# A change to a kernel

A Trainium2 kernel in raw Bass for eight cores. Each change is traced through the code before it is run; then its result is given, and at the end why.

## The inputs

From the reference program:

~~~python
D_MODEL = 2048
BATCH = 4
SEQ = 2048
DEPTH = 1
D_MIX = D_MODEL
ATTN_WIDTH = D_MIX // 2
GMLP_WIDTH = D_MIX - ATTN_WIDTH
ATTN_HEAD_DIM = 128
N_ATTN_HEADS = ATTN_WIDTH // ATTN_HEAD_DIM
DIFF_HALF = ATTN_HEAD_DIM // 2
ROPE_DIM = DIFF_HALF // 4
ROPE_THETA = 500000.0
N_GMLP_HEADS = 8
GMLP_HEAD_DIM = GMLP_WIDTH // N_GMLP_HEADS
CHUNK = 128
Q_BLOCK = 128
QK_WIDTH = N_ATTN_HEADS * 2 * DIFF_HALF
IN_WIDTH = 2 * QK_WIDTH + ATTN_WIDTH + 2 * GMLP_WIDTH
D_FF = 5632
CONV_WIDTH = 3
PLE_DIM = 256
EPS = 1e-6
kernel_name = "hybrid_diffattn_gmlp_convffn_encoder"
def setup_inputs(seed: int = 0) -> dict:
    key = jax.random.key(seed)
    ks = jax.random.split(key, 24)
    f32 = jnp.float32
    nrm = lambda k, shape, s: jax.random.normal(k, shape, f32) * s
    gain = lambda k, shape: 1.0 + 0.05 * jax.random.normal(k, shape, f32)
    L = DEPTH
    x = jax.random.normal(ks[0], (BATCH, SEQ, D_MODEL), f32)
    p = jax.random.normal(ks[1], (DEPTH, BATCH, SEQ, PLE_DIM), f32)
    positions = jnp.broadcast_to(jnp.arange(SEQ, dtype=jnp.int32), (BATCH, SEQ))
    return {
        "x": x,
        "p": p,
        "positions": positions,
        "g_mix": gain(ks[2], (L, D_MODEL)),
        "w_in": nrm(ks[3], (L, D_MODEL, IN_WIDTH), D_MODEL ** -0.5),
        "lambda_q1": nrm(ks[4], (L, DIFF_HALF), 0.1),
        "lambda_k1": nrm(ks[5], (L, DIFF_HALF), 0.1),
        "lambda_q2": nrm(ks[6], (L, DIFF_HALF), 0.1),
        "lambda_k2": nrm(ks[7], (L, DIFF_HALF), 0.1),
        "g_subln": gain(ks[8], (L, ATTN_HEAD_DIM)),
        "gmlp_ln_g": gain(ks[9], (L, GMLP_WIDTH)),
        "gmlp_ln_b": nrm(ks[10], (L, GMLP_WIDTH), 0.02),
        "w_spatial": nrm(ks[11], (L, N_GMLP_HEADS, CHUNK, CHUNK), CHUNK ** -0.5),
        "b_spatial": gain(ks[12], (L, N_GMLP_HEADS, CHUNK)),
        "w_out": nrm(ks[13], (L, D_MIX, D_MODEL), D_MIX ** -0.5),
        "g_ffn": gain(ks[14], (L, D_MODEL)),
        "w_up": nrm(ks[15], (L, D_MODEL, 2 * D_FF), D_MODEL ** -0.5),
        "conv_w": nrm(ks[16], (L, CONV_WIDTH, 2 * D_FF), CONV_WIDTH ** -0.5),
        "conv_b": nrm(ks[17], (L, 2 * D_FF), 0.02),
        "w_down": nrm(ks[18], (L, D_FF, D_MODEL), D_FF ** -0.5),
        "g_ple": gain(ks[19], (L, D_MODEL)),
        "w_ple_gate": nrm(ks[20], (L, D_MODEL, D_MODEL), D_MODEL ** -0.5),
        "w_ple_up": nrm(ks[21], (L, PLE_DIM, D_MODEL), PLE_DIM ** -0.5),
        "g_final": gain(ks[22], (D_MODEL,)),
    }
~~~

## The kernel

This version passes the check below. Parts that the changes do not touch are left out, as marked.

~~~python
import itertools
import math
from contextlib import ExitStack
import numpy as np
import concourse.bass as bass
import concourse.mybir as mybir
from concourse.bass_utils import run_bass_kernel_spmd
F32 = mybir.dt.float32
BF16 = mybir.dt.bfloat16
I32 = mybir.dt.int32
AF = mybir.ActivationFunctionType
ALU = mybir.AluOpType
AX = mybir.AxisListType
D = 2048
S = 2048
NOWN = 1024
DFF = 5632
EPS = 1e-6
TWO_PI = 2.0 * math.pi
NB = 342
BLK = ((0, 342), (342, 342), (684, 342))
NT = 1026
GROUPS = ((0, 15), (15, 15), (30, 14))
OJ = list(range(8, 16)) + list(range(8))
class Sig:
    def __init__(self, sem, known):
        self.sem, self.known, self.n, self.value = sem, known, 0, {}
    def mark(self, key=None, by=1):
        self.n += by
        if key is not None:
            assert key not in self.value, key
            self.value[key] = self.n
        return self.sem, by
    def at(self, key):
        return self.sem, 1 if self.known is None else self.known[key]
def build_nc():
    known = build(None)[1]
    return build(known)[0]
def build(known):
    nc = bass.Bass("TRN2", target_bir_lowering=False, dynamic_dma_scratch_size=4096)
    def din(name, shape, dt=F32):
        return nc.dram_tensor(name, list(shape), dt, kind="ExternalInput").ap()
# ... lines 43 to 65 left out
    y_d = nc.dram_tensor("y", [16, 128, NOWN], F32, kind="ExternalOutput").ap()
    TOTAL = 225000 // 4
    with ExitStack() as es:
        big = es.enter_context(nc.sbuf_tensor("big", [128, TOTAL], F32))
        ps = es.enter_context(nc.psum_tensor("ps", [128, 8, 512], F32))
        sigs = {}
        def sig(name):
            s = Sig(es.enter_context(nc.semaphore(name)), None if known is None else known["sig"][name])
            sigs[name] = s
            return s
        top = [0]
        def carve(nbytes):
            o = top[0]
            top[0] += (nbytes + 31) // 32 * 32
            assert top[0] <= TOTAL * 4, top[0]
            return o
# ... lines 82 to 105 left out
        ZW = carve(6 * 4096)
        ZT = carve(2 * 4128)
        ZR = carve(4128)
        ZRO = carve(4128)
        ZS = carve(3 * 2080)
# ... lines 111 to 122 left out
        ZQ = carve(1376)
# ... lines 124 to 132 left out
        XS = [V(Z4 + i * 4096, F32, 1024) for i in range(4)]
        SQ = [V(Z6 + i * 4096, F32, 1024) for i in range(2)]
        ACC = [V(Z6 + 8192 + i * 4096, F32, 1024) for i in range(2)]
        TC = V(ZT, F32, 1032)
        TS = V(ZT + 4128, F32, 1032)
        rown = V(ZR, F32, 1032)
        roth = V(ZRO, F32, 1024)
        KS = [V(ZS + i * 2080, BF16, 1040) for i in range(3)]
        KB = [V(ZS + i * 1040, BF16, 512) for i in range(6)]
        RT = [V(Z6 + 8256 + i * 2048, F32, 512) for i in range(4)]
        TO = [V(Z4 + i * 4096, F32, 1024) for i in range(2)]
# ... lines 144 to 152 left out
        SPT = [ut[0][:, 0:512], ut[1][:, 0:512]]
# ... lines 154 to 156 left out
        RQ = [V(ZRO + 640, F32, 342), V(ZRO + 2016, F32, 342)]
        ZH = [Z1 + 4104 * j + 2736 for j in range(8)]
        Pb = [V(o, BF16, 2, NB) for o in [ZT + i * 1368 for i in range(6)] + [ZS + 4104] + ZH[0:5]]
        NP = len(Pb)
        XO = V(ZS, F32, 2, NB)
        OO = V(ZS + 2736, F32, NB)
        qz = [V(o, BF16, 2, NB) for o in (ZRO + 2052, carve(1376))]
        RM = V(ZR + 2 * 1368, F32, NB)
        LA = V(ZR, F32, 2, NB)
        S3 = [[V(ZRO + i * 684, BF16, NB) for i in range(3)], [V(o, BF16, NB) for o in (ZH[5], ZH[5] + 684, ZH[6])]]
        RS = V(ZH[7], F32, NB)
        hsq = V(ZQ, F32, NB)
        h = V(Z1, F32, 16, NT)
        ZE = Z1 + 65664
# ... lines 171 to 179 left out
        hac3 = ta[0]
# ... lines 181 to 185 left out
        sqc = [V(ZT + i * 4128, F32, 512) for i in range(2)]
        def b3(ap):
            return ap[:, 0:3 * NB].rearrange("p (a b) -> p a b", a=3)
        def h2(j):
            return h[:, j, 0:1024].rearrange("p (a b) -> p a b", a=2)
        WK, WV, WKR, WQ, WO, WFF = 0, 6, 14, 32, 40, 88
# ... lines 192 to 199 left out
        for g, (p0, n) in enumerate(GROUPS):
            stages += [("up", p) for p in range(p0 + (1 if g else 0), p0 + n)]
            if g < 2:
                stages.append(("up", GROUPS[g + 1][0]))
            stages.append(("down", g))
        WUP, WDN = {}, {}
        for kind, p in stages:
# ... lines 207 to 213 left out
        WG = len(wsrc)
        wsrc += [wg_d[t] for t in range(16)]
        NWT = len(wsrc)
        MID = (0, 6, 1, 2, 7, 3, 4, 8, 5, 0, 9, 6, 1, 10, 2, 7, 11, 3, 4, 12, 8, 5, 0, 9, 6)
        def wslot(n):
            if n < 60:
                return n % 6
            if n < 85:
                return MID[n - 60]
            return (n - 84) % 6 if n < WG + 6 else n - WG
        WOFF = [ZW + i * 4096 for i in range(6)] + [Z3 + i * 4096 for i in range(8)] + [Z4 + 20480 + i * 4096 for i in range(2)]
        def wt(n, a=16, b=128):
            return V(WOFF[wslot(n)], BF16, a, b)
        w_in = [sig("weight_slot%d" % i) for i in range(16)]
        w_done = {}
        x_in = [sig("x_slot%d" % i) for i in range(4)]
        c_in = {n: sig("const_" + n) for n in ("gcols", "invf", "lamv", "gsub", "lncols", "cw", "wsT", "bias", "pT", "wpu")}
        pos_in = sig("positions")
        kb_out = [sig("k_piece%d_moved" % i) for i in range(6)]
        ks_out = [sig("q_piece%d_moved" % i) for i in range(3)]
        h_in = [sig("residual%d" % i) for i in range(8)]
        hh_in = [sig("residual_halo%d" % i) for i in range(2)]
        y_out = [sig("y_stored%d" % i) for i in range(4)]
        pe_k = sig("pe_keys_and_norms")
        pe_v = sig("pe_values")
        pe_g = sig("pe_gating_and_queries")
        pe_s = sig("pe_scores")
        pe_o = sig("pe_attention_sums")
        pe_w = sig("pe_output_projection")
        pe_u = sig("pe_up")
        pe_d = sig("pe_down")
        pe_p = sig("pe_gate")
        a_x = sig("act_x")
        a_t = sig("act_tables")
        a_g = sig("act_gating")
        a_e = sig("act_exp")
        a_n = sig("act_attention_norms")
        a_h = sig("act_residual")
        a_f = sig("act_ffn")
        a_p = sig("act_gate")
        d_c = sig("dve_constants")
        d_x = sig("dve_x_and_keys")
        d_t = sig("dve_tables")
        d_g = sig("dve_gating_and_queries")
        d_n = sig("dve_attention")
        d_m = sig("dve_mixing")
        d_h = sig("dve_residual")
        d_f = sig("dve_ffn")
        d_p = sig("dve_gate")
        p_x = sig("pool_x")
        p_f = sig("pool_ffn")
        def used(n, s, key):
            w_done[n] = (s, key)
        XB = ((xgb, 0, roth, 8), (xgb, 1, roth, 12), (xga, 0, rown, 0), (xga, 1, rown, 4))
        x_src = [xo_d[bk, i] for bk in range(2) for i in range(8)] + [xa_d[bk, i] for bk in range(2) for i in range(8)]
        x_src += [xh_d[i] for i in range(2)]
        MORE = {0: (0, 1, 2, 3), 2: (4,), 3: (5,), 4: (6,), 5: (7,)}
        SQN = [(b, i) for b in range(4) for i in range(1, 8)]
        VBANK = (6, 7, 0, 1, 2, 3)
        TB = ((0, 1, 2), (3, 4, 5))
        units = [(b, hh) for b in range(3) for hh in range(8)]
        TABLE = ["pos", "ang"] + [s + str(i) for i in range(2) for s in "ABCDEFGH"]
        side = [("halo", 0), ("halo", 1)] + [(s, 0) for s in TABLE] + [("norm", 0)] + [(s, 1) for s in TABLE]
        def side_steps(n):
            a = sum(1 + (i + 1) % 2 for i in range(n))
            return side[a:] if n == 31 else side[a:a + 1 + (n + 1) % 2]
        def rope_pieces(dst, src, which, c, x0, n):
            d0 = 64 * c + 48 + 8 * which
            return dst[d0:d0 + 8, :, x0:x0 + n], src[64 * c:64 * c + 64, 0:n]
        def rest_pieces(j):
            out = []
            for ch in range(16):
                a0, a1 = max(128 * j, 48 * ch), min(128 * j + 128, 48 * ch + 48)
                if a0 < a1:
                    out.append((64 * (ch % 2) + a0 - 48 * ch, ch // 2, a0 - 128 * j, a1 - a0))
            return out
        def vbank_before(n, b):
            return max((m for m in range(n) if VBANK[m % 6] == b), default=None)
        FILL = (2, 2) + (0,) * 9 + (2, 2, 2, 2, 2, 2, 1, 2, 1, 0, 0, 2, 2, 2, 1, 1, 1, 1, 1, 1, 0)
        NSTEP = 16 * 24
        LAG = 2
# ... lines 295 to 306 left out
        for k in range(NSTEP + LAG):
            ready += [(b, j) for half in range(2) for b, j, n in fills.get((k, half), ()) if n == 15]
            if k < NSTEP and k % 16 in (2, 12) and ready:
                flush[k] = ready.pop(0)
        flush_end = ready + [(b, j) for r in rest for b, j, n in r if n == 15]
        def obank(b, j):
            return 7 if b == 0 or j < 14 else j - 14
        DB = ((6, 7), (0, 1), (2, 3), (4, 5))
# ... lines 315 to 320 left out
        GB = ((0, 384), (384, 384), (768, 256))
        def tensor_program(pe):
            def mm(out, lhsT, rhs, start, stop):
                return pe.matmul(out, lhsT=lhsT, rhs=rhs, start=start, stop=stop)
            def weight(n):
                pe.wait_ge(*w_in[wslot(n)].at(n))
# ... lines 327 to 340 left out
            def norm_sums(key, acc, n, tiles, b):
                mm(ps[:, b, 0:n], onesf, acc[:, 0:n], True, True).then_inc(*pe_k.mark(("row", key)))
                for t in range(tiles):
                    m = mm(ps[:, b + 1, t:t + 1], acc[:, t * 128:(t + 1) * 128], onesf[:, 0:1], True, True)
                m.then_inc(*pe_k.mark(("col", key)))
# ... lines 346 to 357 left out
            def value_bank(n):
                b = VBANK[n % 6]
                m = vbank_before(n, b)
                if m is not None:
                    pe.wait_ge(*a_x.at(("v", m)))
                elif b < 6:
                    pe.wait_ge(*d_x.at(("rest", b + 2, 3)))
                else:
                    pe.wait_ge(*d_x.at(("col", 3)))
                return b
            def value_mm(n, b, kc, half):
                i = n % 16
                xg, t = (xgb, i) if i < 8 else (xga, i - 8)
                return mm(ps[:, b, :], xg[:, kc, t * 128:(t + 1) * 128], wt(WV + 4 * half + kc // 4, 4, 512)[:, kc % 4, :], kc == 0, kc == 15)
            def value_side(n):
                if ("norm", 0) in side_steps(n):
                    pe.wait_ge(*d_x.at(("rest", 7, 3)))
                    pe.wait_ge(*d_x.at("halo_fold"))
                    norm_sums("halo", ACC[1], 2, 1, 4)
# ... lines 377 to 416 left out
            def own_tile(w, t, name):
                weight(w)
                for bi, (x0, n) in enumerate(BLK):
                    for kc in range(16):
                        m = mm(ps[:, TB[t % 2][bi], 0:n], wt(w)[:, kc, :], xga[:, kc, x0:x0 + n], kc == 0, kc == 15)
                m.then_inc(*pe_g.mark((name, t)))
                used(w, pe_g, (name, t))
# ... lines 424 to 464 left out
            def split_sum(weights, i, bank):
                for n in range(3):
                    m = mm(ps[:, bank, 0:NB], weights, S3[i][n], n == 0, n == 2)
                return m
# ... lines 469 to 482 left out
            def weighted(k):
# ... lines 484 to 492 left out
                if kt % 8 == 7:
# ... lines 494 to 497 left out
                    for w in range(16):
                        g = w % 4
                        m = mm(ps[32 * g:32 * g + 32, 6, 0:NB], onesb[:, 0:32], Pb[(k - 7 + w // 2) % NP][:, w % 2, :],
                               kt == 7 and w < 4, kt == 15 and w >= 12)
                    m.then_inc(*pe_o.mark(("sum", k // 8)))
            bank7 = [(a_g, ("v", 17))]
            def spatial(n):
                grp, hh = n // 8, n % 8
                pe.wait_ge(*bank7[0][0].at(bank7[0][1]))
                if n == 0:
                    pe.wait_ge(*d_g.at(("vn", 8)))
                for i in range(4):
                    m = mm(ps[:, 7, i * 128:(i + 1) * 128], gel[:, 4 * grp + i, hh * 128:(hh + 1) * 128], wsTb[:, hh, :], True, True)
                m.then_inc(*pe_o.mark(("sp", n)))
                bank7[0] = (d_m, ("sp", n))
            def spatial_halo():
                pe.wait_ge(*bank7[0][0].at(bank7[0][1]))
                for hh in range(8):
                    m = mm(ps[:, 7, 2 * hh:2 * hh + 2], gel[:, 8, hh * 128:(hh + 1) * 128], wsTb[:, hh, 0:2], True, True)
                m.then_inc(*pe_o.mark("sp_halo"))
                bank7[0] = (d_m, "sp_halo")
            def sub_norm(u):
                pe.wait_ge(*bank7[0][0].at(bank7[0][1]))
                pe.wait_ge(*d_n.at(("sq3", u)))
                split_sum(onesb, 1, 7).then_inc(*pe_o.mark(("sub", u)))
                bank7[0] = (d_n, ("rm", u))
            def row_sum(u, c):
                if c == 0:
                    pe.wait_ge(*d_n.at(("s3", u)))
                else:
                    pe.wait_ge(*a_n.at(("ln", u, 0)))
                split_sum(selw[c], 0, 6).then_inc(*pe_o.mark(("row", u, c)))
# ... lines 530 to 665 left out
            def norm_sum(bk, again, b):
                c0, n = GB[bk]
                mm(ps[:, b, 0:n], onesf, hac3[:, c0:c0 + n], True, True).then_inc(*pe_p.mark(("ss", bk, again)))
            for bk, (c0, n) in enumerate(GB):
                for j in range(16):
# ... lines 671 to 676 left out
                    else:
                        pe.wait_ge(*d_p.at(("a", g - 4)))
                    if g == 3:
                        pe.wait_ge(*d_p.at(("rstd", 0, 0)))
                    for kc in range(16):
                        if g == 0:
                            pe.wait_ge(*a_f.at(("xp", kc)))
                        m = mm(ps[:, ga, 0:n], wt(WG + j)[:, kc, :], xp[:, kc, c0:c0 + n], kc == 0, kc == 15)
                    m.then_inc(*pe_p.mark(("g", g)))
                    if g == 0:
                        pe.wait_ge(*d_f.at("sums"))
                        norm_sum(0, 0, 6)
                        norm_sum(1, 0, 7)
                        norm_sum(2, 0, 5)
                    if g >= 4:
                        pe.wait_ge(*d_p.at(("b", g - 4)))
                    if j == 3 and bk > 0:
                        pe.wait_ge(*d_p.at(("sum", bk - 1, 15)))
                        norm_sum(bk - 1, 1, 7)
                        pe.wait_ge(*d_p.at(("rstd", bk - 1, 1)))
                    if g == 0:
                        pe.wait_ge(*c_in["pT"].at(0))
                        pe.wait_ge(*c_in["wpu"].at(0))
                    elif g == 2:
                        pe.wait_ge(*d_p.at(("rstd", 2, 0)))
                    elif g == 3:
                        pe.wait_ge(*d_p.at(("rstd", 1, 0)))
                    for kc in range(2):
                        m = mm(ps[:, pb, 0:n], wpu[:, kc, j * 128:(j + 1) * 128], pTb[:, kc, c0:c0 + n], kc == 0, kc == 1)
                    m.then_inc(*pe_p.mark(("p", g)))
            c0, n = GB[2]
            pe.wait_ge(*d_p.at(("a", 44)))
            pe.wait_ge(*d_p.at(("sum", 2, 14)))
            mm(ps[:, 0, 0:n], onesf, hac3[:, c0:c0 + n], True, False)
            pe.wait_ge(*a_p.at(("sq", 47)))
            mm(ps[:, 0, 0:n], onesf, sqc[1][:, 0:n], False, True).then_inc(*pe_p.mark("last"))
        def scalar_program(ac):
            def act(out, in_, func, **kw):
                return ac.activation(out=out, in_=in_, func=func, **kw)
            def piece(blk, i):
                p = 8 * blk + i
                xg, bk = XB[blk][0], XB[blk][1]
                xs = XS[p % 4]
                ac.wait_ge(*x_in[p % 4].at(p))
                if p == 0:
# ... lines 722 to 724 left out
                if i == 0:
                    if blk >= 2:
                        ac.wait_ge(*pe_k.at(("col", blk - 2)))
                    act(ACC[blk % 2], xs, AF.Square).then_inc(*a_x.mark(("sq", blk, 0)))
                else:
                    q = SQN.index((blk, i))
                    if q >= 2:
                        ac.wait_ge(*d_x.at(("add",) + SQN[q - 2]))
                    act(SQ[q % 2], xs, AF.Square).then_inc(*a_x.mark(("sq", blk, i)))
            def norm(key, dst, n, tile, tiles):
                ac.wait_ge(*d_x.at(("row", key)))
                act(dst, dst, AF.Ln).then_inc(*a_x.mark(("row_ln", key)))
                ac.wait_ge(*a_x.at(("row_ln", key)))
                act(dst, dst, AF.Exp, scale=-0.5).then_inc(*a_x.mark(("row", key)))
                tok = rtok[:, tile:tile + tiles]
                ac.wait_ge(*d_x.at(("col", key)))
                act(tok, tok, AF.Ln).then_inc(*a_x.mark(("col_ln", key)))
                ac.wait_ge(*a_x.at(("col_ln", key)))
                act(tok, tok, AF.Exp, scale=-0.5).then_inc(*a_x.mark(("col", key)))
# ... lines 744 to 760 left out
            def value_side(n):
                for what, which in side_steps(n):
                    if what == "halo":
                        ac.wait_ge(*x_in[which].at(32 + which))
                        ac.wait_ge(*d_x.at(("add",) + SQN[26 + which]))
                        act(SQ[which], XS[which], AF.Square).then_inc(*a_x.mark(("sq", "halo", which)))
                    elif what == "norm":
                        norm("halo", rown[:, 1024:1026], 2, 16, 1)
                    elif what[0] == "G":
                        tab = ((TO, (TC, TS))[which][int(what[1])])[:, 0:(1024, NT)[which]]
                        ac.wait_ge(*d_t.at((which, "F" + what[1])))
                        act(tab, angk[:, 0:(1024, NT)[which]], AF.Sin).then_inc(*a_t.mark((which, what)))
            for n in range(32):
                i = n % 16
                T = 8 + i if i < 8 else i - 8
# ... lines 776 to 785 left out
            for half in range(2):
# ... lines 787 to 789 left out
                for t in range(9):
                    n = 9 * half + t
                    T = t if t < 8 else 16
# ... lines 793 to 805 left out
            def row_log(u, c):
                ac.wait_ge(*pe_o.at(("row", u, c)))
                if u:
                    ac.wait_ge(*d_n.at(("o", u - 1)))
                else:
                    ac.wait_ge(*d_g.at(("q", 7)))
                act(LA[:, c, :], ps[:, 6, 0:NB], AF.Ln).then_inc(*a_n.mark(("ln", u, c)))
            def row_inverse(u):
                ac.wait_ge(*a_n.at(("ln", u, 1)))
                act(LA, LA, AF.Exp, scale=-1.0).then_inc(*a_n.mark(("inv", u)))
            def sub_log(u):
                ac.wait_ge(*d_n.at(("rm", u)))
                act(RM, RM, AF.Ln).then_inc(*a_n.mark(("rm_ln", u)))
            def sub_rstd(u):
                ac.wait_ge(*a_n.at(("rm_ln", u)))
                act(RM, RM, AF.Exp, scale=-0.5).then_inc(*a_n.mark(("rm", u)))
            hsq_last = [None]
            def square(b, j):
                hd = h[:, j, b * NB:(b + 1) * NB]
                ac.wait_ge(*d_h.at((b, j)))
                if j == 0:
                    act(hacc[:, b * NB:(b + 1) * NB], hd, AF.Square).then_inc(*a_h.mark(("sq", b, j)))
                else:
                    if hsq_last[0]:
                        ac.wait_ge(*d_h.at(("sq",) + hsq_last[0]))
                    act(hsq, hd, AF.Square).then_inc(*a_h.mark(("sq", b, j)))
                    hsq_last[0] = (b, j)
            for k in range(NSTEP):
# ... lines 834 to 836 left out
                if k >= NP:
                    ac.wait_ge(*pe_o.at(("sum", (k - NP) // 8)))
                elif k == 6:
                    ac.wait_ge(*ks_out[1].at(("q", 7)))
# ... lines 841 to 861 left out
            def mlp_rows(j):
                ac.wait_ge(*d_h.at((1, j)))
                act(hg[:, j, 0:2 * NB], h[:, j, 0:2 * NB], AF.Copy, scale=gcols[:, 1, j:j + 1]).then_inc(*a_h.mark(("hg0", j)))
# ... lines 865 to 885 left out
            for kind, p in stages:
# ... lines 887 to 907 left out
                elif p == 2:
                    for j in range(16):
# ... lines 910 to 912 left out
                        if j == 0:
                            ac.wait_ge(*a_f.at(("silu", 43)))
                            act(hac3, hd, AF.Square).then_inc(*a_f.mark(("ss", 0)))
                        else:
                            if j >= 3:
                                ac.wait_ge(*d_f.at(("ssum", j - 2)))
                            act(sq2[j % 2], hd, AF.Square).then_inc(*a_f.mark(("ss", j)))
            def final_rstd(bk, again):
                c0, n = GB[bk]
                r = rffn[:, c0:c0 + n]
                ac.wait_ge(*d_p.at(("rstd", bk, again)))
                act(r, r, AF.Ln).then_inc(*a_p.mark(("rstd_ln", bk, again)))
                ac.wait_ge(*a_p.at(("rstd_ln", bk, again)))
                act(r, r, AF.Exp, scale=-0.5).then_inc(*a_p.mark(("rstd", bk, again)))
            def finish(g):
                bk, j = g // 16, g % 16
                c0, n = GB[bk]
                hd = h[:, j, c0:c0 + n]
                if g == 47:
                    ac.wait_ge(*d_p.at("dummy"))
                    act(dummy, dummy, AF.Ln).then_inc(*a_p.mark("dummy"))
                ac.wait_ge(*d_p.at(("h", g)))
                if j == 0:
                    ac.wait_ge(*pe_p.at(("ss", bk, 0)))
                    act(hac3[:, c0:c0 + n], hd, AF.Square).then_inc(*a_p.mark(("sq", g)))
                else:
                    if j >= 3:
                        ac.wait_ge(*d_p.at(("sum", bk, j - 2)))
                    elif bk:
                        ac.wait_ge(*d_p.at(("sum", bk - 1, 13 + j)))
                    act(sqc[j % 2][:, 0:n], hd, AF.Square).then_inc(*a_p.mark(("sq", g)))
                ac.wait_ge(*a_p.at(("sq", g)))
                act(hd, hd, AF.Copy, scale=gcols[:, 3, j:j + 1]).then_inc(*a_p.mark(("scaled", g)))
            for g in range(48):
                bk, j = g // 16, g % 16
                n = GB[bk][1]
                if g == 0:
                    for b in range(3):
                        final_rstd(b, 0)
                if j == 3 and bk > 0:
                    final_rstd(bk - 1, 1)
                t = gt[g % 4][:, 0:n]
                ac.wait_ge(*d_p.at(("a", g)))
                act(t, t, AF.Sigmoid).then_inc(*a_p.mark(("sig", g)))
                if g:
                    finish(g - 1)
            finish(47)
            final_rstd(2, 1)
        def vector_program(ve):
            def tt(out, a, b, op):
                return ve.tensor_tensor(out=out, in0=a, in1=b, op=op)
            def stt(out, a, s, b, op0, op1):
                return ve.scalar_tensor_tensor(out=out, in0=a, scalar=s, in1=b, op0=op0, op1=op1)
            def ts(out, a, s, op):
                return ve.tensor_scalar(out=out, in0=a, scalar1=s, scalar2=None, op0=op)
            def ts2(out, a, s1, s2, op0, op1):
                return ve.tensor_scalar(out=out, in0=a, scalar1=s1, scalar2=s2, op0=op0, op1=op1)
            def copy(out, a):
                return ve.tensor_copy(out=out, in_=a)
            ve.memset(onesf, 1.0).then_inc(*d_c.mark())
            ve.memset(onesb, 1.0).then_inc(*d_c.mark())
            ve.memset(selw[0], 0.0).then_inc(*d_c.mark())
            ve.memset(selw[1], 0.0).then_inc(*d_c.mark("zero"))
            ve.memset(dummy, 1.0).then_inc(*d_p.mark("dummy"))
            ve.wait_ge(*d_c.at("zero"))
            for g in range(4):
                ve.memset(selw[g % 2][32 * g:32 * g + 32, :], 1.0 / 32).then_inc(*d_c.mark("selw" if g == 3 else None))
            def piece(blk, i):
                a = ACC[blk % 2]
                if i == 0:
                    return
                ve.wait_ge(*a_x.at(("sq", blk, i)))
                if i > 1:
                    ve.wait_ge(*d_x.at(("add", blk, i - 1)))
                tt(a, a, SQ[SQN.index((blk, i)) % 2], ALU.add).then_inc(*d_x.mark(("add", blk, i)))
                if i == 7:
                    ve.wait_ge(*d_x.at(("add", blk, 7)))
                    tt(a[:, 0:512], a[:, 0:512], a[:, 512:1024], ALU.add).then_inc(*d_x.mark(("fold", blk)))
            def norm(key, dst, n, tile, tiles, b):
                ve.wait_ge(*pe_k.at(("row", key)))
                ts2(dst, ps[:, b, 0:n], 1.0 / D, EPS, ALU.mult, ALU.add).then_inc(*d_x.mark(("row", key)))
                ve.wait_ge(*pe_k.at(("col", key)))
                ts2(rtok[:, tile:tile + tiles], ps[:, b + 1, 0:tiles], 1.0 / D, EPS, ALU.mult, ALU.add).then_inc(*d_x.mark(("col", key)))
            kb_last = {}
            kb_n = [0]
            def k_slot():
                i = kb_n[0] % 6
                if kb_n[0] >= 6:
                    ve.wait_ge(*kb_out[i].at(kb_n[0] - 6))
                kb_n[0] += 1
                return i
# ... lines 1004 to 1034 left out
            def halo(i):
                a = ACC[1]
                ve.wait_ge(*x_in[i].at(32 + i))
                tt(xga[:, 8 * i:8 * i + 8, 1024:1152], XS[i].rearrange("p (a b) -> p a b", a=8),
                   gcols[:, 0, 8 * i:8 * i + 8].unsqueeze(2).broadcast_to([128, 8, 128]), ALU.mult).then_inc(*d_x.mark(("halo_x", i)))
                ve.wait_ge(*a_x.at(("sq", "halo", i)))
                if i == 0:
                    ve.wait_ge(*pe_k.at(("col", 3)))
# ... lines 1043 to 1165 left out
            def query_pad(u):
                b, hh = units[u]
                if u >= 2:
                    ve.wait_ge(*pe_s.at(16 * (u - 1) - 1))
                if b == 0:
                    for t in (0, 1, 2 + 3 * hh // 4, min(7, 2 + (96 * hh + 95) // 128)):
                        ve.wait_ge(*ks_out[(0, 1, 2, 0, 1, 2, 0, 1)[t]].at(("q", t)))
                if u < 2:
                    ve.wait_ge(*d_g.at(("zero", u)))
                for c in range(2):
                    copy(qz[u % 2][64 * c:64 * c + 64, c, :], qT[64 * c:64 * c + 64, hh, b * NB:(b + 1) * NB]).then_inc(
                        *d_n.mark(("qz", u) if c else None))
# ... lines 1178 to 1194 left out
            def split3(src, i, key):
                copy(S3[i][0], src).then_inc(*d_n.mark((key, 0)))
                ve.wait_ge(*d_n.at((key, 0)))
                tt(RS, src, S3[i][0], ALU.subtract).then_inc(*d_n.mark((key, 1)))
                ve.wait_ge(*d_n.at((key, 1)))
                copy(S3[i][1], RS).then_inc(*d_n.mark((key, 2)))
                ve.wait_ge(*d_n.at((key, 2)))
                tt(S3[i][2], RS, S3[i][1], ALU.subtract).then_inc(*d_n.mark(key))
# ... lines 1203 to 1215 left out
            def spatial_halo():
                hx = ut[0][:, 0:16].rearrange("p (a b) -> p a b", a=8)
                ve.wait_ge(*pe_o.at("sp_halo"))
                ve.wait_ge(*d_m.at(("mix", 14)))
                tt(hx, ps[:, 7, 0:16].rearrange("p (a b) -> p a b", a=8), lncols[:, 0, :].unsqueeze(2).broadcast_to([128, 8, 2]), ALU.mult).then_inc(
                    *d_m.mark("halo_scale"))
                ve.wait_ge(*d_m.at("halo_scale"))
                tt(hx, hx, biash[:, :, 0:2], ALU.add).then_inc(*d_m.mark("halo_bias"))
                ve.wait_ge(*d_m.at("halo_bias"))
                tt(mixG[:, :, 1024:1026], mixG[:, :, 1024:1026], hx, ALU.mult).then_inc(*d_m.mark("sp_halo"))
            def sub_norm(u):
                ve.wait_ge(*pe_o.at(("sub", u)))
                ts2(RM, ps[:, 7, 0:NB], 1.0 / 128, EPS, ALU.mult, ALU.add).then_inc(*d_n.mark(("rm", u)))
            def take_sums(u):
                ve.wait_ge(*pe_o.at(("o", 16 * u + 15)))
                if u:
                    ve.wait_ge(*d_n.at(("sq3", u - 1)))
                copy(XO, ps[:, 4:6, 0:NB]).then_inc(*d_n.mark(("xo", u)))
                ve.wait_ge(*pe_o.at(("sum", 2 * u + 1)))
                if u:
                    ve.wait_ge(*pe_o.at(("row", u - 1, 1)))
                split3(ps[:, 6, 0:NB], 0, ("s3", u))
            def project(b, j):
                hd = h[:, j, b * NB:(b + 1) * NB]
                ve.wait_ge(*pe_w.at((b, j)))
                if b == 0 and j % 2 == 0:
                    ve.wait_ge(*h_in[j // 2].at("first"))
                tt(hd, hd, ps[:, obank(b, j), 0:NB], ALU.add).then_inc(*d_h.mark((b, j)))
            def add_square(b, j):
                ha = hacc[:, b * NB:(b + 1) * NB]
                if j:
                    ve.wait_ge(*a_h.at(("sq", b, j)))
                    if j > 1:
                        ve.wait_ge(*d_h.at(("sq", b, j - 1)))
                    tt(ha, ha, hsq, ALU.add).then_inc(*d_h.mark(("sq", b, j)))
            def combine(u):
                ve.wait_ge(*a_n.at(("inv", u)))
                tt(OO, XO[:, 0, :], LA[:, 0, :], ALU.mult).then_inc(*d_n.mark())
                stt(LA[:, 1, :], XO[:, 1, :], neglam, LA[:, 1, :], ALU.mult, ALU.mult).then_inc(*d_n.mark(("o2", u)))
                ve.wait_ge(*d_n.at(("o2", u)))
                tt(OO, OO, LA[:, 1, :], ALU.add).then_inc(*d_n.mark(("o", u)))
                ve.wait_ge(*d_n.at(("o", u)))
                tt(RM, OO, OO, ALU.mult).then_inc(*d_n.mark(("oo", u)))
            def split_square(u):
                ve.wait_ge(*d_n.at(("oo", u)))
                if u:
                    ve.wait_ge(*pe_o.at(("sub", u - 1)))
                split3(RM, 1, ("sq3", u))
            def mixer_rows(u):
                b, hh = units[u]
                ve.wait_ge(*a_n.at(("rm", u)))
                stt(mixA[:, hh, b * NB:(b + 1) * NB], OO, gsubc, RM, ALU.mult, ALU.mult).then_inc(*d_n.mark(("out", u)))
                ve.wait_ge(*d_n.at(("out", u)))
# ... lines 1269 to 1314 left out
            def late_add(m_):
                ve.wait_ge(*a_h.at(("late", m_)))
                if m_ > 1:
                    ve.wait_ge(*d_h.at(("late", m_ - 1)))
                tt(hacc2, hacc2, hq[OJ[m_] % 2], ALU.add).then_inc(*d_h.mark(("late", m_) if m_ < 15 else "sums"))
# ... lines 1320 to 1332 left out
            for kind, p in stages:
# ... lines 1334 to 1361 left out
                else:
                    for j in range(16):
                        b = DB[dn % 4][0]
                        ve.wait_ge(*pe_d.at(dn))
                        tt(h2(j), h2(j), ps[:, b:b + 2, :], ALU.add).then_inc(*d_f.mark(("down", dn)))
                        if p == 2 and j:
                            ve.wait_ge(*a_f.at(("ss", j)))
                            if j > 1:
                                ve.wait_ge(*d_f.at(("ssum", j - 1)))
                            tt(hac3, hac3, sq2[j % 2], ALU.add).then_inc(*d_f.mark(("ssum", j) if j < 15 else "sums"))
                        dn += 1
            def final_scale(bk, again, b):
                c0, n = GB[bk]
                ts2(rffn[:, c0:c0 + n], ps[:, b, 0:n], 1.0 / D, EPS, ALU.mult, ALU.add).then_inc(*d_p.mark(("rstd", bk, again)))
            def add_square_p(g):
                bk, j = g // 16, g % 16
                c0, n = GB[bk]
                if j:
                    ac_ = hac3[:, c0:c0 + n]
                    ve.wait_ge(*a_p.at(("sq", g)))
                    if j > 1:
                        ve.wait_ge(*d_p.at(("sum", bk, j - 1)))
                    tt(ac_, ac_, sqc[j % 2][:, 0:n], ALU.add).then_inc(*d_p.mark(("sum", bk, j)))
            fin = []
            lastc = []
            def store_ready(g):
                bk, j = g // 16, g % 16
                c0, n = GB[bk]
                hd = h[:, j, c0:c0 + n]
                ve.wait_ge(*a_p.at(("rstd", bk, 1)))
                ve.wait_ge(*a_p.at(("scaled", g)))
                tt(hd, hd, rffn[:, c0:c0 + n], ALU.mult).then_inc(*d_p.mark(("y", g)))
            def finish(g):
                bk, j = g // 16, g % 16
                c0, n = GB[bk]
                hd = h[:, j, c0:c0 + n]
                t = gt[g % 4][:, 0:n]
                if g == 47:
                    add_square_p(lastc.pop(0))
                ve.wait_ge(*pe_p.at(("p", g)))
                ve.wait_ge(*a_p.at(("sig", g)))
                tt(t, ps[:, 2 * (g % 4) + 1, 0:n], t, ALU.mult).then_inc(*d_p.mark(("b", g)))
                ve.wait_ge(*d_p.at(("b", g)))
                tt(hd, hd, t, ALU.add).then_inc(*d_p.mark(("h", g)))
                if lastc:
                    add_square_p(lastc.pop(0))
                if g < 47:
                    lastc.append(g)
                fin.append(g)
                if fin[0] // 16 < bk and (j >= 3 or fin[0] // 16 < bk - 1) and g < 47:
                    store_ready(fin.pop(0))
            for g in range(48):
                bk, j = g // 16, g % 16
                c0, n = GB[bk]
                if g == 0:
                    for i in range(3):
                        ve.wait_ge(*pe_p.at(("ss", i, 0)))
                        final_scale(i, 0, (6, 7, 5)[i])
                if j == 3 and bk > 0:
                    ve.wait_ge(*pe_p.at(("ss", bk - 1, 1)))
                    final_scale(bk - 1, 1, 7)
                ve.wait_ge(*pe_p.at(("g", g)))
                if j == 0:
                    ve.wait_ge(*a_p.at(("rstd", bk, 0)))
                if g >= 4:
                    ve.wait_ge(*d_p.at(("h", g - 4)))
                tt(gt[g % 4][:, 0:n], ps[:, 2 * (g % 4), 0:n], rffn[:, c0:c0 + n], ALU.mult).then_inc(*d_p.mark(("a", g)))
                if g:
                    finish(g - 1)
            finish(47)
            while len(fin) > 16:
                store_ready(fin.pop(0))
            ve.wait_ge(*pe_p.at("last"))
            final_scale(2, 1, 0)
            while fin:
                store_ready(fin.pop(0))
        def gpsimd_program(pl):
            def weight(n):
                src, s = wsrc[n], wslot(n)
                before = max((m for m in range(n) if wslot(m) == s), default=None)
                if s >= 6 and 60 <= n < 85 and before is None:
                    pl.wait_ge(*pe_s.at(16 * (11 + s) - 1))
                elif n >= WG + 6:
                    pl.wait_ge(*pe_d.at(47))
                elif before is not None and known is not None:
                    name, value = known["done"][before]
                    pl.wait_ge(sigs[name].sem, value)
                dst = V(WOFF[s], BF16, 2048) if len(src.shape) == 2 else V(WOFF[s], BF16, src.shape[1], 128)
                pl.dma_start(out=dst, in_=src).then_inc(*w_in[s].mark(n, 16))
            def piece(blk, i):
                p = 8 * blk + i
                xg, bk = XB[blk][0], XB[blk][1]
                pl.wait_ge(*x_in[p % 4].at(p))
                if p == 0:
                    pl.wait_ge(*c_in["gcols"].at(0))
                k1 = 2 * i + 1
                pl.tensor_scalar(out=xg[:, k1, bk * 512:bk * 512 + 512], in0=XS[p % 4][:, 512:1024], scalar1=gcols[:, 0, k1:k1 + 1], scalar2=None,
                                 op0=ALU.mult).then_inc(*p_x.mark(p))
            weight(0)
            weight(1)
            for i in range(8):
                piece(0, i)
                if i in (2, 4, 6, 7):
                    pl.wait_ge(*a_x.at(("copy", 0, (1, 3, 5, 7)[(2, 4, 6, 7).index(i)])))
                    weight((2, 3, 4, 5)[(2, 4, 6, 7).index(i)])
            for blk in range(1, 4):
                for i in range(8):
                    piece(blk, i)
            for n in range(6, 12):
                weight(n)
            pl.dma_start(out=wsTb, in_=wsT_d).then_inc(*c_in["wsT"].mark(0, 16))
            for n in range(12, 94):
                weight(n)
            pl.wait_ge(*pe_o.at(("sum", 47)))
            for i in range(2):
                pl.memset(hf[i][:, 0:1], 0.0).then_inc(*p_f.mark("zero" if i else None))
            for n in range(94, WUP[34] + 8):
                weight(n)
            pl.wait_ge(*pe_d.at(31))
            pl.dma_start(out=pTb, in_=pT_d).then_inc(*c_in["pT"].mark(0, 16))
            pl.dma_start(out=wpu, in_=wpu_d).then_inc(*c_in["wpu"].mark(0, 16))
            for n in range(WUP[34] + 8, NWT):
                weight(n)
        def sync_program(sp):
            def const(name, out, in_):
                sp.dma_start(out=out, in_=in_).then_inc(*c_in[name].mark(0, 16))
            def x_piece(p):
                if p >= 4:
                    sp.wait_ge(*a_x.at(("sq", (p - 4) // 8, (p - 4) % 8)))
                    sp.wait_ge(*p_x.at(p - 4))
                if p < 34:
                    sp.dma_start(out=XS[p % 4], in_=x_src[p]).then_inc(*x_in[p % 4].mark(p, 16))
            kb_n = [0]
            def move_keys(pieces, blk, key):
                i = kb_n[0] % 6
                col = (1024 if blk < 2 else 0) + XB[blk][1] * 512
                sp.wait_ge(*d_x.at(key))
                for n, (d0, hh, s0, m) in enumerate(pieces):
                    sp.dma_start(out=kT[d0:d0 + m, hh, col:col + 512], in_=KB[i][s0:s0 + m, :]).then_inc(
                        *kb_out[i].mark(kb_n[0] if n == len(pieces) - 1 else None, 16))
                kb_n[0] += 1
            def move_rotated(blk, which):
                i = kb_n[0] % 6
                col = (1024 if blk < 2 else 0) + XB[blk][1] * 512
                sp.wait_ge(*d_x.at(("rope", blk, which)))
                for c in range(2):
                    dst, src = rope_pieces(kT, KB[i], which, c, col, 512)
                    sp.dma_start(out=dst, in_=src).then_inc(*kb_out[i].mark(kb_n[0] if c else None, 16))
                kb_n[0] += 1
                if kb_n[0] > 26:
                    kb_out[i].mark("all", 0)
# ... lines 1513 to 1520 left out
            for blk in range(4):
# ... lines 1522 to 1528 left out
                for t in range(2, 8):
                    move_keys(rest_pieces(t - 2), blk, ("rest", t, blk))
                    if blk < 3 and t < 6 and 8 * blk + 14 + t < 34:
                        x_piece(8 * blk + 14 + t)
            sp.wait_ge(*a_x.at(("sq", 3, 7)))
            sp.wait_ge(*p_x.at(31))
            sp.dma_start(out=posi[:, 0:1024], in_=pos_d[0]).then_inc(*pos_in.mark(0, 16))
# ... lines 1536 to 1542 left out
            def move_queries(s, pieces, t):
                for n, (d0, hh, s0, m) in enumerate(pieces):
                    sp.dma_start(out=qT[d0:d0 + m, hh, 0:NT], in_=KS[s][s0:s0 + m, 0:NT]).then_inc(
                        *ks_out[s].mark(("q", t) if n == len(pieces) - 1 else None, 16))
# ... lines 1547 to 1554 left out
            def residual_first(i):
                sp.dma_start(out=h[:, 2 * i:2 * i + 2, 0:512], in_=src_h[0][i]).then_inc(*h_in[i].mark(None, 16))
                sp.dma_start(out=h[:, 2 * i:2 * i + 2, 512:684], in_=src_h[1][i][:, :, 0:172]).then_inc(*h_in[i].mark("first", 16))
            def residual_last(i):
                sp.wait_ge(*h_in[i].at("first"))
                sp.dma_start(out=h[:, 2 * i:2 * i + 2, 684:1024], in_=src_h[1][i][:, :, 172:512]).then_inc(*h_in[i].mark("last", 16))
            def residual_halo(i):
                src = xh_d[i].rearrange("p (a b) -> p a b", a=8)[:, :, 0:2]
                sp.dma_start(out=h[:, 8 * i:8 * i + 8, 1024:1026], in_=src).then_inc(*hh_in[i].mark("tail", 16))
# ... lines 1564 to 1571 left out
                        sp.wait_ge(*d_m.at("sp_halo"))
                    residual_first(u - 5)
                else:
                    residual_last(u - 9)
            residual_halo(1)
            sp.wait_ge(*pe_o.at(("sum", 47)))
            residual_last(0)
            residual_last(1)
            sp.wait_ge(*pe_o.at(("sub", 23)))
            residual_last(2)
            residual_last(3)
            residual_halo(0)
            for g in range(48):
                bk, j = g // 16, g % 16
                c0, n = GB[bk]
                sp.wait_ge(*d_p.at(("y", g)))
                sp.dma_start(out=y_d[j, :, c0:c0 + n], in_=h[:, j, c0:c0 + n]).then_inc(*y_out[j % 4].mark(g, 16))
            for i in range(4):
                sp.wait_ge(*y_out[i].at(44 + i))
        with nc.Block() as block:
            @block.tensor
            def _(eng):
                tensor_program(eng)
            @block.scalar
            def _(eng):
                scalar_program(eng)
            @block.vector
            def _(eng):
                vector_program(eng)
            @block.gpsimd
            def _(eng):
                gpsimd_program(eng)
            @block.sync
            def _(eng):
                sync_program(eng)
        done = {n: (next(m for m in sigs if sigs[m] is s), s.value[key]) for n, (s, key) in w_done.items()}
    return nc, {"sig": {n: s.value for n, s in sigs.items()}, "done": done}
def make_in_maps(inp):
    x = np.asarray(inp["x"], np.float32)
    p = np.asarray(inp["p"], np.float32)[0]
    pos = np.asarray(inp["positions"], np.int32)
    sq = lambda k: np.ascontiguousarray(np.asarray(inp[k], np.float32)[0])
    ca = np.ascontiguousarray
    w_in, w_out, w_up, w_down = sq("w_in"), sq("w_out"), sq("w_up"), sq("w_down")
    w_gate, w_pleup = sq("w_ple_gate"), sq("w_ple_up")
    rep = lambda v: ca(np.broadcast_to(v, (128,) + v.shape))
    cols = lambda v: ca(v.reshape(-1, 128).T)
    gcols = ca(np.stack([cols(sq("g_mix")), cols(sq("g_ffn")), cols(sq("g_ple")), cols(np.asarray(inp["g_final"], np.float32))], axis=1))
    lncols = ca(np.stack([cols(sq("gmlp_ln_g")), cols(sq("gmlp_ln_b"))], axis=1))
    gsub = ca(sq("g_subln").reshape(128, 1))
    lamv = rep(np.stack([sq("lambda_q1"), sq("lambda_k1"), sq("lambda_q2"), sq("lambda_k2")]))
    invf = np.tile(np.repeat((500000.0 ** (-np.arange(0, 16, 2, dtype=np.float32) / 16)).astype(np.float32), 8), 2).reshape(128, 1)
    def ftiles(w):
        n = w.shape[1] // 128
        return ca(w.reshape(16, 128, n, 128).transpose(2, 1, 0, 3).reshape(n, 128, 2048))
    def ttiles(w):
        return ca(w.reshape(4, 4, 128, 2, 512).transpose(3, 0, 2, 1, 4).reshape(2, 4, 128, 2048))
# ... lines 1629 to 1635 left out
    wpu = ca(w_pleup.reshape(2, 128, D).transpose(1, 0, 2))
    ws = sq("w_spatial")
    bs = sq("b_spatial")
    cwv = sq("conv_w")
    cbv = sq("conv_b")
    def xpieces(t, n):
        k = 1024 // n
        f = t.T.reshape(16 // k, k, 128, t.shape[0] // n, n)
        return ca(f.transpose(3, 0, 2, 1, 4).reshape(t.shape[0] // n, 16 // k, 128, 1024))
# ... lines 1645 to 1662 left out
def assemble(results):
    out = np.empty((4, S, D), np.float32)
    for c in range(8):
        b, hf = c // 2, c % 2
        y = np.asarray(results[c]["y"], np.float32).reshape(D, NOWN).T
        if hf == 0:
            out[b, :NOWN] = y
        else:
            out[b, NOWN:] = y[::-1]
    return out
def kernel(**inputs):
    nc = build_nc()
    maps = make_in_maps(inputs)
    res = run_bass_kernel_spmd(nc, maps, core_ids=list(range(8)))
    return assemble(res.results)
~~~

## The check

Each version is built for the chip and then run in the instruction-level simulator with its race detector on. The run must end, and the outputs must be finite and agree with the reference within bounds. A version can fail by a data race, a semaphore race, a deadlock, NaN or inf, wrong values, a read of memory that it has not written, or a refusal by the build. The simulator fills memory that was never written with NaN and refuses most reads of bytes that still belong to an earlier tile.

## Change 1, to the kernel above

~~~diff
--- before.py
+++ after.py
@@ -234,6 +234,7 @@
         h_in = [sig("residual%d" % i) for i in range(8)]
         hh_in = [sig("residual_halo%d" % i) for i in range(2)]
         y_out = [sig("y_stored%d" % i) for i in range(4)]
+        y_tail = [sig("y_last_stored%d" % i) for i in range(2)]
         pe_k = sig("pe_keys_and_norms")
         pe_v = sig("pe_values")
         pe_g = sig("pe_gating_and_queries")
@@ -262,6 +263,7 @@
         d_p = sig("dve_gate")
         p_x = sig("pool_x")
         p_f = sig("pool_ffn")
+        p_g = sig("pool_gate")
         def used(n, s, key):
             w_done[n] = (s, key)
         XB = ((xgb, 0, roth, 8), (xgb, 1, roth, 12), (xga, 0, rown, 0), (xga, 1, rown, 4))
@@ -691,7 +693,7 @@
                     if g >= 4:
                         pe.wait_ge(*d_p.at(("b", g - 4)))
                     if j == 3 and bk > 0:
-                        pe.wait_ge(*d_p.at(("sum", bk - 1, 15)))
+                        pe.wait_ge(*p_g.at(("sum", bk - 1, 15)))
                         norm_sum(bk - 1, 1, 7)
                         pe.wait_ge(*d_p.at(("rstd", bk - 1, 1)))
                     if g == 0:
@@ -706,7 +708,7 @@
                     m.then_inc(*pe_p.mark(("p", g)))
             c0, n = GB[2]
             pe.wait_ge(*d_p.at(("a", 44)))
-            pe.wait_ge(*d_p.at(("sum", 2, 14)))
+            pe.wait_ge(*p_g.at(("sum", 2, 14)))
             mm(ps[:, 0, 0:n], onesf, hac3[:, c0:c0 + n], True, False)
             pe.wait_ge(*a_p.at(("sq", 47)))
             mm(ps[:, 0, 0:n], onesf, sqc[1][:, 0:n], False, True).then_inc(*pe_p.mark("last"))
@@ -937,9 +939,9 @@
                     act(hac3[:, c0:c0 + n], hd, AF.Square).then_inc(*a_p.mark(("sq", g)))
                 else:
                     if j >= 3:
-                        ac.wait_ge(*d_p.at(("sum", bk, j - 2)))
+                        ac.wait_ge(*p_g.at(("sum", bk, j - 2)))
                     elif bk:
-                        ac.wait_ge(*d_p.at(("sum", bk - 1, 13 + j)))
+                        ac.wait_ge(*p_g.at(("sum", bk - 1, 13 + j)))
                     act(sqc[j % 2][:, 0:n], hd, AF.Square).then_inc(*a_p.mark(("sq", g)))
                 ac.wait_ge(*a_p.at(("sq", g)))
                 act(hd, hd, AF.Copy, scale=gcols[:, 3, j:j + 1]).then_inc(*a_p.mark(("scaled", g)))
@@ -958,6 +960,11 @@
                     finish(g - 1)
             finish(47)
             final_rstd(2, 1)
+            c0, n = GB[2]
+            for g in range(33, 48, 2):
+                j = g % 16
+                ac.wait_ge(*d_p.at(("y", g)))
+                ac.dma_start(out=y_d[j, :, c0:c0 + n], in_=h[:, j, c0:c0 + n]).then_inc(*y_tail[j % 4 // 2].mark(g, 16))
         def vector_program(ve):
             def tt(out, a, b, op):
                 return ve.tensor_tensor(out=out, in0=a, in1=b, op=op)
@@ -1373,17 +1380,7 @@
             def final_scale(bk, again, b):
                 c0, n = GB[bk]
                 ts2(rffn[:, c0:c0 + n], ps[:, b, 0:n], 1.0 / D, EPS, ALU.mult, ALU.add).then_inc(*d_p.mark(("rstd", bk, again)))
-            def add_square_p(g):
-                bk, j = g // 16, g % 16
-                c0, n = GB[bk]
-                if j:
-                    ac_ = hac3[:, c0:c0 + n]
-                    ve.wait_ge(*a_p.at(("sq", g)))
-                    if j > 1:
-                        ve.wait_ge(*d_p.at(("sum", bk, j - 1)))
-                    tt(ac_, ac_, sqc[j % 2][:, 0:n], ALU.add).then_inc(*d_p.mark(("sum", bk, j)))
             fin = []
-            lastc = []
             def store_ready(g):
                 bk, j = g // 16, g % 16
                 c0, n = GB[bk]
@@ -1396,17 +1393,11 @@
                 c0, n = GB[bk]
                 hd = h[:, j, c0:c0 + n]
                 t = gt[g % 4][:, 0:n]
-                if g == 47:
-                    add_square_p(lastc.pop(0))
                 ve.wait_ge(*pe_p.at(("p", g)))
                 ve.wait_ge(*a_p.at(("sig", g)))
                 tt(t, ps[:, 2 * (g % 4) + 1, 0:n], t, ALU.mult).then_inc(*d_p.mark(("b", g)))
                 ve.wait_ge(*d_p.at(("b", g)))
                 tt(hd, hd, t, ALU.add).then_inc(*d_p.mark(("h", g)))
-                if lastc:
-                    add_square_p(lastc.pop(0))
-                if g < 47:
-                    lastc.append(g)
                 fin.append(g)
                 if fin[0] // 16 < bk and (j >= 3 or fin[0] // 16 < bk - 1) and g < 47:
                     store_ready(fin.pop(0))
@@ -1482,6 +1473,15 @@
             pl.dma_start(out=wpu, in_=wpu_d).then_inc(*c_in["wpu"].mark(0, 16))
             for n in range(WUP[34] + 8, NWT):
                 weight(n)
+            for g in range(47):
+                bk, j = g // 16, g % 16
+                c0, n = GB[bk]
+                if j:
+                    total = hac3[:, c0:c0 + n]
+                    pl.wait_ge(*a_p.at(("sq", g)))
+                    if j > 1:
+                        pl.wait_ge(*p_g.at(("sum", bk, j - 1)))
+                    pl.tensor_tensor(out=total, in0=total, in1=sqc[j % 2][:, 0:n], op=ALU.add).then_inc(*p_g.mark(("sum", bk, j)))
         def sync_program(sp):
             def const(name, out, in_):
                 sp.dma_start(out=out, in_=in_).then_inc(*c_in[name].mark(0, 16))
@@ -1581,13 +1581,15 @@
             residual_last(2)
             residual_last(3)
             residual_halo(0)
-            for g in range(48):
+            for g in list(range(32)) + list(range(32, 48, 2)):
                 bk, j = g // 16, g % 16
                 c0, n = GB[bk]
                 sp.wait_ge(*d_p.at(("y", g)))
                 sp.dma_start(out=y_d[j, :, c0:c0 + n], in_=h[:, j, c0:c0 + n]).then_inc(*y_out[j % 4].mark(g, 16))
             for i in range(4):
-                sp.wait_ge(*y_out[i].at(44 + i))
+                sp.wait_ge(*y_out[i].at(44 + i if i % 2 == 0 else 28 + i))
+            for i in range(2):
+                sp.wait_ge(*y_tail[i].at(45 + 2 * i))
         with nc.Block() as block:
             @block.tensor
             def _(eng):
~~~

### Trace

1. Hunks in order.
- Signals: adds `y_tail` (two) and `p_g`.
- PE, j == 3: the wait before `norm_sum(bk - 1, 1, 7)` moves from `d_p` to `p_g` ("sum", bk-1, 15).
- PE tail: the wait for ("sum", 2, 14) moves to `p_g`.
- Scalar `finish`: the two waits guarding `sqc[j % 2]` move to `p_g`, keys unchanged.
- Scalar tail: odd stores g = 33..47 from `h` to `y_d`, on `y_tail[j % 4 // 2]`.
- Vector: `add_square_p`, `lastc` and their calls go, along with the waits on `a_p` ("sq", g) and the chained `d_p` sums.
- Pool: after all weights, g = 0..46 adds `sqc[j % 2]` into `hac3`, marking `p_g`.
- Sync: g = 32..46 even only; final waits altered.

2. Store counts. Odd g = 33, 35, ..., 47 has j = 1, 3, ..., 15, so `j % 4 // 2` alternates 0, 1. Slot 0 ends at g = 45 and slot 1 at g = 47, which match `at(45 + 2 * i)`. Each slot gets four DMAs, 64 in all, and the waits name the full 64. On `y_out`, i = 0 and 2 end at 44 and 46, and i = 1 and 3 end at 29 and 31, equal to `28 + i`. Every store is waited for in full, and each waits `d_p` ("y", g) before reading `h`. No store is lost or doubled.

3. Does Pool reach its new loop? Weights WG to WG+5 wait on earlier users of slots 0..5; the ten after that wait `pe_d` at 47. None waits on the gate phase, so the loop starts without needing its own result. `hac3` and `sqc` are carved from the SBUF tensor `big` as fp32, so a Pool `tensor_tensor` may read and write them; no PSUM operand is involved. Operand legality closes.

4. Is the first addend written? For g = 1, Pool waits `a_p` ("sq", 1). Scalar has by then written `hac3[:, 0:384]` at g = 0 with the wait `ac.wait_ge(*a_p.at(("sq", g)))` following it, and `sqc[1]` at g = 1. Both are complete. The same holds at g = 2, plus `p_g` ("sum", 0, 1) for the accumulator. At the first trips, reads are of written bytes.

5. `p_g` values: sums 1..15 of block 0 are 1..15, block 1 is 16..30, block 2 is 31..44 (j = 1..14, since the loop stops at g = 46). PE's tail needs 44, which is the last mark, and then adds `sqc[1]` of g = 47 itself. Nothing waits for a key never marked in the printed lines. The lines near 671 to 676 are left out; nothing is assumed about them.

6. Reuse of `sqc` within a block. Scalar at g = 5 (j = 5) writes `sqc[1]` after `p_g` ("sum", 0, 3), whose Pool add read `sqc[1]` at j = 3. At g = 47 the wait is ("sum", 2, 13), again the previous reader of `sqc[1]`. Parity matches, so j >= 3 closes by `ac.wait_ge(*p_g.at(("sum", bk, j - 2)))`.

7. Reuse across a block boundary. For `bk` = 1, j = 1 (g = 17), scalar writes `sqc[1][:, 0:384]`. Its last reader is Pool's add for g = 15, which is ("sum", 0, 15), `p_g` value 15. The wait is `("sum", bk - 1, 13 + j)` with j = 1, that is ("sum", 0, 14), value 14. That sum read `sqc[0]`. At j = 2 (g = 18) the write goes to `sqc[0]` and the wait is ("sum", 0, 15), the reader of `sqc[1]`. The parities are crossed, so g = 17 is not covered by its own `p_g` wait.

8. What covered it before? In the old vector `finish(16)`, ("h", 16) was followed by `add_square_p(15)`, and ("h", 17) came in the next `finish`, later on the same vector queue and the same semaphore `d_p`. Scalar's `ac.wait_ge(*d_p.at(("h", g)))` at g = 17 therefore implied that sum 15 was done. With the add on Pool, ("h", 17) says nothing about Pool's sum 15.

9. Is there another path from Pool's sum 15 to scalar's square 17? Before it, scalar executes the sigmoid of g = 18, waiting `d_p` ("a", 18), then `finish(17)`. The vector product for 18 waits on `pe_p` ("g", 18), `d_p` ("h", 14) and, at j == 0, `a_p` ("rstd", 1, 0). None of these follows sum 15. PE first waits for `p_g` value 15 at j == 3, g = 19, after marking ("g", 19), and its later signals are ("ss", 0, 1) and then ("p", 19). These come after PE has marked ("p", 17) and ("g", 18), so ("h", 17) does not depend on them. Scalar at g = 16, j = 0, writes `hac3[:, 384:768]` and waits `pe_p` ("ss", 1, 0), an old sum. No wait on `p_g` at 15 or more occurs on any of these paths.

10. Reverse direction: Pool's sum 15 waits only `a_p` ("sq", 15) and `p_g` 14. So Pool's read of `sqc[1][:, 0:384]` and scalar's write of those same bytes for g = 17 have no order in either direction. The write may also land first and put the wrong square into the sum, but the missing order exists on every schedule. The Trainium skill's architecture page says engines run in parallel and synchronise only through semaphores, so queue position on the vector engine cannot stand in for this.

11. The same at `bk` = 2: g = 33 writes `sqc[1]`, waiting for ("sum", 1, 14) = 29, while the Pool add for g = 31 is 30. It recurs there.

12. Remaining places. `hac3` for block 0 is read by PE only after `p_g` 15, and block 1 after 30; block columns are disjoint. Final `rffn` scaling still follows the PE sum. Vector's removed `a_p` waits guarded only the removed adds; `store_ready` keeps its own waits on ("rstd", bk, 1) and ("scaled", g). No wait cycle appears: Pool waits scalar's square g, and scalar waits sums of earlier g. The stores from the ACT queue come after `final_rstd(2, 1)`, and vector's stores of block 2 need only that, so the tail does not lock.

13. Weighing. Counts, operands, liveness and progress close. The one fault is the boundary reuse of `sqc[1]` at g = 17, repeated at g = 33: its order used to come through the vector queue, and the unchanged key now names the other slot's sum. A happens-before race detector should report scalar's write against Pool's read before any value comparison. The forecast is a data race.

Verdict before the run: it fails with a data race (chance of passing: 4 in 100).

### Result

The version failed with a data race.

~~~text
RaceCondition: Single-core race (core 0)
WRITE(big) without proper synchronization with prior op READ(big) which is Pool instruction #296, but this WRITE is only synchronized with Pool instructions through #295.
Prior Instruction I-20481 :  PL TensorTensor out=[dt.float32@big_set+50320:[[56250, 128], [1, 384]]] in=[dt.float32@big_set+50320:[[56250, 128], [1, 384]], dt.float32@big_set+49288:[[56250, 128], [1, 384]]] op=AluOpType.add  update:S[pool_gate]++1
Current Instruction I-16335 : ACT Activation out=[dt.float32@big_set+49288:[[56250, 128], [1, 384]]] in=[dt.float32@big_set+1410:[[56250, 128], [1, 384]], 0, 1, 0] func=ActivationFunctionType.Square  update:S[act_gate]++1
~~~

## Trying a fix

Step 7 found this fault. The message's ACT write at 49288 is `sqc[1]` for g = 17 (input 1410 = 1026 + 384); its Pool op #296 is ("sum", 0, 15), while the wait stops at #295, sum 14. Key `16 - j` names each slot's last reader, also at step 11's g = 33.

~~~diff
--- before.py
+++ after.py
@@ -942,5 +942,5 @@
                         ac.wait_ge(*p_g.at(("sum", bk, j - 2)))
                     elif bk:
-                        ac.wait_ge(*p_g.at(("sum", bk - 1, 13 + j)))
+                        ac.wait_ge(*p_g.at(("sum", bk - 1, 16 - j)))
                     act(sqc[j % 2][:, 0:n], hd, AF.Square).then_inc(*a_p.mark(("sq", g)))
                 ac.wait_ge(*a_p.at(("sq", g)))
~~~

At j = 1 scalar now waits for sum 15, the last Pool read of `sqc[1]`; at j = 2 sum 14 covers `sqc[0]`. Sum 15 needs only square 15 and sum 14, both before square 17, so no wait cycle forms. Totals and space stay as they were. The remaining risk is a second fault hidden behind the first, in the moved stores or in left-out lines; the printed orders for `hac3`, `rffn` and `h` hold. Chance of passing: 93 in 100.

The patched version passed the check.

The run confirms that `16 - j` closes the reported race with no new failure in the check; it does not test g = 33 alone, and the patched version was not run on a chip. The patch cures the fault and keeps the adds on Pool. Scalar's square at g = 17 no longer overlaps Pool's sum 15, which is an order the program needs. Reading 1410 as 1026 + 384 assumes that `h` starts at 0, a left-out line.

## Why change 1 failed

The deciding rule is that scalar may rewrite `sqc[j % 2]` only after the last reader of that slot has finished. The old expression, with 13 + j, also stood in the passing kernel. There `add_square_p(15)` ran on vector after ("h", 16) and before ("h", 17), so `ac.wait_ge(*d_p.at(("h", g)))` covered it. With sum 15 on Pool, that wait no longer does, and the wait for sum 14 stops one add short. The Trainium skill's architecture page calls unsynced access to the same memory a real hazard, so a chip could be harmed too, by a late Pool read taking the wrong square.

The trace in hindsight. The forecast of the trace was right. Step 7 decided it, and steps 8 and 9 explain the lost cover and rule out other paths.

Step 12 is false in "read by PE only after `p_g` 15, and block 1 after 30": `norm_sum(0, 0, 6)` and `norm_sum(1, 0, 7)` read them at g = 0, after `d_f` "sums". Its "need only that" holds: `store_ready` also waits ("scaled", g), but every such mark comes before ("rstd", 2, 1) on the same `a_p`, so that wait implies it.

Step 3 rests partly on left-out lines for the earlier weight users. The result bears out step 10. Step 11's recurrence at g = 33 was not run on its own; the patched version closes it, waiting for ("sum", 1, 15) = 30.

To carry over. When an accumulation over alternating buffers moves to another engine, recompute for each block boundary which sum last read the slot about to be rewritten, because the old engine's queue order may have covered a wait that names the other slot.
